# A change to a kernel

A Trainium2 kernel in Tile. Each change is traced through the code before it is run; then its result is given, and at the end why.

## The inputs

From the reference program:

~~~python
D_MODEL = 1024
BATCH = 1
SEQ = 512
DEPTH = 1
DEC_BATCH = 1
DEC_SEQ = 32
PAST_LEN = 256
CHUNK = 64
PLE_DIM = 256
EPS = 1e-6
NEG_INF = -1e30
N_HEADS_A = 16
HEAD_DIM_A = 64
ATT_WIDTH = N_HEADS_A * HEAD_DIM_A
LEFT_CHUNKS = 8
ATT_PAST = LEFT_CHUNKS * CHUNK
BAND = ATT_PAST + CHUNK
REL_CLIP = 128
SSM_EXPAND = 2
D_INNER = SSM_EXPAND * D_MODEL
SSM_HEAD_DIM = 64
N_HEADS_S = D_INNER // SSM_HEAD_DIM
N_GROUPS = 4
HEADS_PER_GROUP = N_HEADS_S // N_GROUPS
D_STATE = 128
SSM_CONV = 4
CONV_DIM = D_INNER + 2 * N_GROUPS * D_STATE
D_FF = 3 * D_MODEL
FFN_CONV = 3
IN_SIZES = (ATT_WIDTH, ATT_WIDTH, ATT_WIDTH, D_INNER, CONV_DIM, N_HEADS_S, 2 * D_MODEL)
N_IN = 3 * ATT_WIDTH + D_INNER + CONV_DIM + N_HEADS_S + 2 * D_MODEL
kernel_name = 'hybrid_streaming_band_attn_ssd_convffn_step'
~~~

The reference program's inputs, by name, type and shape:

~~~text
x_prompt: float32 [1, 512, 1024]
x_sample: float32 [1, 32, 1024]
cache_k: float32 [1, 1, 256, 16, 64]
cache_v: float32 [1, 1, 256, 16, 64]
state_ssm: float32 [1, 1, 32, 64, 128]
state_conv_ssm: float32 [1, 1, 3, 3072]
state_conv_ffn: float32 [1, 1, 2, 6144]
p_prompt: float32 [1, 1, 512, 256]
p_sample: float32 [1, 1, 32, 256]
g_mix: float32 [1, 1024]
w_in: float32 [1, 1024, 10272]
b_gate: float32 [1, 2048]
g_q: float32 [1, 64]
g_k: float32 [1, 64]
rel_bias: float32 [1, 16, 257]
conv_ssm_w: float32 [1, 4, 3072]
conv_ssm_b: float32 [1, 3072]
dt_bias: float32 [1, 32]
a_log: float32 [1, 32]
d_skip: float32 [1, 32]
g_ssm: float32 [1, 2048]
w_proj_a: float32 [1, 1024, 1024]
w_proj_b: float32 [1, 2048, 1024]
w_out: float32 [1, 1024, 1024]
g_ffn: float32 [1, 1024]
w_up: float32 [1, 1024, 6144]
ffn_conv_w: float32 [1, 3, 6144]
ffn_conv_b: float32 [1, 6144]
w_down: float32 [1, 3072, 1024]
g_ple: float32 [1, 1024]
w_ple_gate: float32 [1, 1024, 1024]
w_ple: float32 [1, 256, 1024]
~~~

## The kernel

This version passes the check below. Parts that the changes do not touch are left out, as marked.

~~~python
from collections import deque
from contextlib import ExitStack
import concourse.bass as bass
import concourse.tile as tile
from concourse import mybir
from concourse._compat import with_exitstack
from concourse.masks import make_identity
F32 = mybir.dt.float32
F32R = mybir.dt.float32r
AF = mybir.ActivationFunctionType
ALU = mybir.AluOpType
MUL, ADD, SUB, MAX, MIN = ALU.mult, ALU.add, ALU.subtract, ALU.max, ALU.min
D = 1024
SEQ = 512
SMP = 32
T = SEQ + SMP
HALF = T // 2
KD = 8
PAST = 256
NKS = PAST + SMP
NPAIR = 8
NG = 4
DFF = 3072
CONV = 3072
PLE = 256
EPS = 1e-6
NEG = -1e30
EROW = 640
XW = 3 + SEQ + 3 + SMP
UW = 2 + SEQ + 2 + SMP
C_Z, C_XS, C_B, C_C, C_DT, C_G = 3072, 5120, 7168, 7680, 8192, 8224
def dense_steps():
    def proj(g):
        return [("xbc", "B", g), ("xbc", "C", g)] + [("xbc", "x", i) for i in range(4 * g, 4 * g + 4)]
    def z(g):
        return [("z", i) for i in range(4 * g, 4 * g + 4)]
    def qkv(m):
        return [("qk", m, 0), ("qk", m, 1), ("v", m)]
# ... lines 39 to 48 left out
    def up(t):
        return [(n, i) for i in range(8 * t, 8 * t + 8) for n in ("ug", "uv")]
    def down(t):
        return [("down", t, m) for m in range(8)]
# ... lines 53 to 86 left out
def unit_order():
    return [u for st in dense_steps() for u in units_of(st)]
V_GMIX, V_GSSM, V_GFFN, V_GPLE = 0, 8, 24, 32
V_BG = 40
V_GQ, V_GK = 56, 57
V_DSK = 58
V_CW, V_CB = 74, 74 + 96
V_FW, V_FB = 194, 194 + 144
V_N = 386
@with_exitstack
def trunk(ctx: ExitStack, tc: tile.TileContext, a):
    nc = tc.nc
    V, S, G = nc.vector, nc.scalar, nc.gpsimd
    last_pe = [None]
    class Ordered:
        def _pin(self, ins):
            if last_pe[0] is not None:
                tc.add_manual_dep(ins.ins, last_pe[0].ins.name, ORDER, reason="order")
            last_pe[0] = ins
            return ins
        def matmul(self, *args, **kw):
            return self._pin(nc.tensor.matmul(*args, **kw))
        def transpose(self, *args, **kw):
            return self._pin(nc.tensor.transpose(*args, **kw))
    PE = Ordered()
    order = unit_order()
    LE = "natural_log_exp_and_others"
    ORDER = mybir.DependencyInfo(mybir.DependencyClass.NoSync, mybir.DependencyReason.DATA)
    const = ctx.enter_context(tc.tile_pool(name="const", bufs=1))
    wp = ctx.enter_context(tc.tile_pool(name="wp", bufs=1))
    ep = ctx.enter_context(tc.tile_pool(name="ep", bufs=1))
    pp = ctx.enter_context(tc.tile_pool(name="pp", bufs=1, space=bass.MemoryType.PSUM))
    dram = ctx.enter_context(tc.tile_pool(name="dram", bufs=1, space=bass.MemoryType.DRAM))
    tp = ctx.enter_context(tc.tile_pool(name="tp", bufs=1))
    sp_stack = ExitStack()
    pools = {"sp": sp_stack.enter_context(tc.tile_pool(name="sp", bufs=1))}
# ... lines 123 to 126 left out
    def slot(dt=F32, name="t", src=None):
        src = free_slots if src is None else src
        pool, i = src.popleft()
        t = pool.tile([128, T], dt, tag=f"t{i}", name=name, bufs=1)
        held[id(t)] = (t, pool, i, src)
        return t
    def done(*ts):
        for t in ts:
            _, pool, i, src = held.pop(id(t))
            src.append((pool, i))
    def eslot(name="e", dt=F32):
        return ep.tile([128, XW], dt, tag="e", name=name, bufs=6)
    def dps(name="dps"):
        return pp.tile([128, 2, 512], F32, tag="d", name=name, bufs=2)
    def sps(name="sps"):
        return pp.tile([128, 512], F32, tag="s", name=name, bufs=4)
    def spt(shape, tag, bufs):
        return pools["sp"].tile(shape, F32, tag=tag, name=tag, bufs=bufs)
    def h2(ap):
        return ap.rearrange("p (h f) -> p h f", f=HALF)
    def pv(ps, p0=0, p1=128):
        return ps[p0:p1, :, :HALF]
    def big(name):
        return const.tile([128, T], F32, tag=name, name=name)
    S.preload_act_table_set(LE)
    vec = const.tile([128, V_N], F32, name="vec")
    xt = []
    def load_x(k):
        t = slot(name="xin", src=qkv_slots)
        nc.sync.dma_start(t, a["xT"][:, k, :])
        xt.append(t)
    nc.sync.dma_start(vec[:, 0:V_BG], a["vec"][:, 0:V_BG])
    load_x(0)
    r0 = wp.tile([128, 2, 1024], F32, tag="wr", name="wr", bufs=2)
    for k, c0, c1 in ((1, 0, 256), (2, 256, 512), (4, 512, 1024)):
        for u in range(2):
            nc.sync.dma_start(r0[:, u, c0:c1], a["w"][0, :, u, c0:c1])
        while len(xt) <= k:
            load_x(len(xt))
    for k in range(5, KD):
        load_x(k)
    r1 = wp.tile([128, 2, 1024], F32, tag="wr", name="wr", bufs=2)
# ... lines 169 to 173 left out
    ctx_s = const.tile([128, 24, 3], F32, name="ctx_s")
    nc.sync.dma_start(ctx_s, a["ctx_s"])
    hb = const.tile([128, 2, 32], F32, name="hb")
    ctx_f = const.tile([128, 48, 2], F32, name="ctx_f")
    cso = const.tile([128, 24, 6], F32, name="cso")
    cfo = const.tile([128, 48, 4], F32, name="cfo")
# ... lines 180 to 189 left out
    PF = 1
    def load(j):
        if 2 * j < len(order) and j not in raws:
            r = wp.tile([128, 2, 1024], F32, tag="wr", name="wr", bufs=2)
            nc.sync.dma_start(r, a["w"][j])
            raws[j] = r
    def prep(u):
        if u >= len(order) or u in ready or u in used:
            return
        load(u // 2)
        r = raws[u // 2][:, u % 2, :]
        hi = wp.tile([128, 1024], F32R, tag="wh", name="wh", bufs=2)
        lo = wp.tile([128, 1024], F32R, tag="wl", name="wl", bufs=2)
# ... lines 203 to 209 left out
    def prep_part(u, r, c0, c1):
        hi, lo = ready[u]
        return (S.copy(hi[:, c0:c1], r[:, c0:c1]),
                V.tensor_tensor(lo[:, c0:c1], r[:, c0:c1], hi[:, c0:c1].bitcast(F32), op=SUB))
    class Joined:
        def __init__(self, *t):
            self.t = t
        def __getitem__(self, k):
            c0, c1 = k[1].start, k[1].stop
            return self.t[c0 // 512][k[0], c0 % 512 : c0 % 512 + c1 - c0]
    class Banks:
        def __init__(self, *t):
            self.t = t
        def __getitem__(self, k):
            return self.t[k[1]][k[0], k[2]]
    third = []
    def prep_third():
        third.extend(slot(F32R, n) for n in ("wh", "wh", "wl", "wl"))
        ready[2] = Joined(*third[:2]), Joined(*third[2:])
        return [prep_part(2, r1[:, 0, :], c, c + 512) for c in (0, 512)][-1]
    pos = [0]
    def next_unit(kind, k0, c0):
        u = pos[0]
        assert order[u] == (kind, k0, c0), (order[u], kind, k0, c0)
        pos[0] += 1
        for i in range(u, u + PF + 1):
            prep(i)
        used.add(u)
        return ready.pop(u)
    def mm3(ps, wh, wl, ah, al, first, last):
        for n, (w, x) in enumerate(((wh, ah), (wh, al), (wl, ah))):
            for h in range(2):
                PE.matmul(
                    ps[:, h, :HALF],
                    lhsT=w,
                    rhs=x[:, h * HALF : (h + 1) * HALF],
                    start=first and n == 0,
                    stop=last and n == 2,
                )
# ... lines 249 to 251 left out
    class Dense:
        def __init__(self):
            self.steps = dense_steps()
            self.i = 0
            self.count = 0
            self.cur = None
            self.later = []
# ... lines 259 to 271 left out
        def chunk(self):
# ... lines 273 to 286 left out
            else:
                wh, wl = c
            mm3(ps, wh, wl, *acts[n], n == 0, n == len(ch) - 1)
            self.count += 1
            if n + 1 < len(ch):
                self.cur = (ps, ch, acts, n + 1)
                return
# ... lines 294 to 296 left out
        def start(self):
            sts = self.steps[:3]
            pss = [dps() for _ in range(2)]
            ws = [next_unit(*units_of(st)[0]) for st in sts[:2]]
            pss.append(Banks(sps("dpa"), sps("dpb")))
            pos[0] += 1
            used.add(2)
            ws.append(ready.pop(2))
            seq = [(n, i) for n in range(KD) for i in range(2)] + [(n, 2) for n in range(KD)]
            for j, (n, i) in enumerate(seq):
                w = ws[i]
                o = 128 * n
                mm3(pss[i], w[0][:, o : o + 128], w[1][:, o : o + 128], *acts_of[sts[i][0]](sts[i])[n], n == 0,
# ... lines 310 to 315 left out
            for f in [xbc_evac(ps, *st[1:]) for st, ps in zip(sts, pss)]:
                f()
            self.defer(4, dt_product)
        def run(self, n):
            for _ in range(n):
                self.chunk()
        def until(self, st):
            e = self.steps.index(st)
            while self.i <= e:
                self.chunk()
        def defer(self, n, fn):
            self.later.append((self.count + n, fn))
    dense = Dense()
    def split(x):
        hi, lo = slot(F32R, "hi"), slot(F32R, "lo")
        S.copy(hi, x)
        V.tensor_tensor(lo, x, hi.bitcast(F32), op=SUB)
        return hi, lo
    last = []
    def split_g(x, g):
        hi, lo = slot(F32R, "hi"), slot(F32R, "lo")
        last[:] = (S.activation(hi, x, AF.Copy, scale=g),
                   V.scalar_tensor_tensor(lo, x, g, hi.bitcast(F32), op0=MUL, op1=SUB))
        return hi, lo
    def add_sq(acc, x, first, eng):
        if first:
            S.activation(acc, x, AF.Square)
        else:
            q = eslot("sq")
            S.activation(q[:, :T], x, AF.Square)
            eng.tensor_tensor(acc, acc, q[:, :T], op=ADD)
    def sum_parts(acc):
        hi, lo = eslot("ah", F32R), eslot("al", F32R)
        S.copy(hi[:, :T], acc)
        V.tensor_tensor(lo[:, :T], acc, hi[:, :T].bitcast(F32), op=SUB)
        return hi, lo
    def rstd_of(dst, acc, scale, after=None):
        pre = S.preload_act_table_set(LE) if after else None
        if after:
            tc.add_manual_dep(pre.ins, after[-1].ins.name, ORDER, reason="table")
        for h in range(2):
            sl = slice(h * HALF, (h + 1) * HALF)
            ps = sps("rps")
            if after:
                for n, part in enumerate(acc):
                    PE.matmul(ps[:, :HALF], lhsT=ones_r, rhs=part[:, sl], start=n == 0, stop=n == 1)
            else:
                PE.matmul(ps[:, :HALF], lhsT=ones, rhs=acc[:, sl], start=True, stop=True)
            ln = S.activation(dst[:, sl], ps[:, :HALF], AF.Ln, bias=eps, scale=scale)
            if pre is not None:
                tc.add_manual_dep(ln.ins, pre.ins.name, ORDER, reason="table")
            S.activation(dst[:, sl], dst[:, sl], AF.Exp, scale=-0.5)
    hx = []
    acc = big("acc")
    rw = [prep(u) for u in range(2)]
    for k in range(KD):
        hx.append(split_g(xt[k], vec[:, V_GMIX + k : V_GMIX + k + 1]))
        if k in (0, 1, 3):
            for u in range(2):
                part = prep_part(u, rw[u], (0, 256, 0, 512)[k], (256, 512, 0, 1024)[k])
        if k == 0:
            sq0 = S.activation(acc, xt[0], AF.Square)
            tc.add_manual_dep(sq0.ins, part[0].ins.name, ORDER, reason="order")
    last_w = prep_third()
    tc.add_manual_dep(last_w[0].ins, last[0].ins.name, ORDER, reason="order")
    nc.sync.dma_start(hb, a["hb"].unsqueeze(0).to_broadcast([128, 2, 32]))
    nc.sync.dma_start(ctx_f, a["ctx_f"])
    ones = const.tile([128, 128], F32, name="ones")
    G.memset(ones, 1.0)
    ident = const.tile([128, 128], F32, name="ident")
    make_identity(nc, ident)
    ones_r = const.tile([128, 128], F32R, name="ones_r")
    G.tensor_copy(ones_r, ones)
    bones = const.tile([128, 128], F32R, name="bones")
    G.memset(bones.bitcast(F32), 0.0)
    for j in range(0, 128, 64):
        G.tensor_copy(bones[j : j + 64, j : j + 64], ones[j : j + 64, j : j + 64])
    tri = const.tile([128, 128], F32, name="tri")
    G.affine_select(out=tri, in_=ones, pattern=[[1, 128]], compare_op=ALU.is_ge, fill=0.0,
                    base=0, channel_multiplier=-1)
    eps = const.tile([128, 1], F32, name="eps")
    G.memset(eps, EPS)
    for k in range(1, KD):
        q = eslot("sq")[:, :T]
        sq = S.activation(q, xt[k], AF.Square)
        add = V.tensor_tensor(acc, acc, q, op=ADD)
        tc.add_manual_dep(sq.ins, last_w[0].ins.name, ORDER, reason="order")
        tc.add_manual_dep(add.ins, last_w[1].ins.name, ORDER, reason="order")
    rstd = big("rstd")
    G.tensor_tensor(dtw.rearrange("p (k h) -> p k h", h=32), dtw.rearrange("p (k h) -> p k h", h=32),
                    vec[:, V_GMIX : V_GMIX + KD].unsqueeze(2).to_broadcast([128, KD, 32]), op=MUL)
    sel = const.tile([128, 32], F32, name="sel")
    for j in range(0, 128, 32):
        G.tensor_copy(sel[j : j + 32], ident[j : j + 32, j : j + 32])
    hv = const.tile([128, 138], F32, name="hv")
    hv0 = V.tensor_scalar(hv[:, 0:120], vec[:, V_CW : V_CW + 120], 0.5, None, op0=MUL)
    tc.add_manual_dep(hv0.ins, add.ins.name, ORDER, reason="order")
    V.tensor_scalar(hv[:, 120:136], vec[:, V_BG : V_BG + 16], 0.5, None, op0=MUL)
    V.tensor_scalar(hv[:, 136:137], vec[:, V_GQ : V_GQ + 1], -0.125, None, op0=MUL)
    gssm_h = const.tile([128, 16], F32, name="gssm_h")
    V.tensor_scalar(gssm_h, vec[:, V_GSSM : V_GSSM + 16], 0.5, None, op0=MUL)
    CH = 5
    tm = const.tile([128, 3, CH, 32], F32, name="tm")
    el = const.tile([128, CH, 32], F32, name="el")
    asc = dram.tile([CH, 32, 128], F32, name="asc")
    evec = dram.tile([16, EROW], F32, name="evec")
    bsc = [dram.tile([128, EROW], F32, name=f"bsc{h}", tag=f"bsc{h}") for h in range(16)]
    def dt_product():
        ps = [sps("dtp") for _ in range(2)]
        for h in range(2):
            for k in range(KD):
                j = 32 * (k % 4)
                PE.matmul(ps[h][j : j + 32, :HALF], lhsT=dtw[:, 32 * k : 32 * k + 32],
                          rhs=xt[k][:, h * HALF : (h + 1) * HALF], start=k < 4, stop=k >= 4)
        done(dtw_t, *xt)
        dtx = slot(name="dtx")
        for h in range(2):
            sl = slice(h * HALF, (h + 1) * HALF)
            V.tensor_tensor(dtx[:, sl], ps[h][:, :HALF], rstd[:, sl], op=MUL)
        dense.defer(6, lambda: dt_softplus(dtx))
    def dt_softplus(dtx):
        tps = sps("tps")
        for c in range(CH):
            q0, q1 = 128 * c, min(128 * c + 128, T)
            PE.matmul(tps[: q1 - q0, 32 * c : 32 * c + 32], lhsT=dtx[:, q0:q1], rhs=sel, start=True, stop=True)
        ws = [slot(name="dtt") for _ in range(2)]
        x, e, r, s2, p, ag = (w[:, 160 * i : 160 * i + 160].rearrange("p (c h) -> p c h", h=32)
                              for w in ws for i in range(3))
        G.memset(x[:, 4], 0.0)
        bb = hb[:, 0].unsqueeze(1)
        V.tensor_tensor(x[:, 0:4], tps[:, 0:128].rearrange("p (c h) -> p c h", h=32),
                        bb.to_broadcast([128, 4, 32]), op=ADD)
        V.tensor_tensor(x[:SMP, 4], tps[:SMP, 128:160], hb[:SMP, 0], op=ADD)
        S.activation(e, x, AF.Abs)
        S.activation(e, e, AF.Exp, scale=-1.0)
        V.tensor_scalar(r, e, 2.0, None, op0=ADD)
        V.reciprocal(r, r)
        V.tensor_tensor(e, e, r, op=MUL)
        V.tensor_tensor(s2, e, e, op=MUL)
        V.tensor_scalar(p, s2, 1.0 / 17, None, op0=MUL)
        for c in (15, 13, 11, 9, 7, 5, 3):
            V.scalar_tensor_tensor(p, p, 1.0 / c, s2, op0=ADD, op1=MUL)
        V.scalar_tensor_tensor(p, p, 1.0, e, op0=ADD, op1=MUL)
        V.tensor_scalar(x, x, 0.0, None, op0=MAX)
        dt = tm[:, 0]
        last_dt = V.scalar_tensor_tensor(dt, p, 2.0, x, op0=MUL, op1=ADD)
        ea = const.tile([128, 32], F32, name="ea")
        S.activation(ea, hb[:, 1], AF.Exp)
        V.scalar_tensor_tensor(ag, dt, -1.0, ea.unsqueeze(1).to_broadcast([128, CH, 32]), op0=MUL, op1=MUL)
        agf = ag.rearrange("p c h -> p (c h)")
        dense.defer(26, lambda: dt_sums(dtx, ws, r, dt, agf, last_dt))
    def dt_sums(dtx, ws, r, dt, agf, last_dt):
        cp = sps("cum")
        PE.matmul(cp[:, 0:128], lhsT=tri, rhs=agf[:, 0:128], start=True, stop=True)
        PE.matmul(cp[:SMP, 128:160], lhsT=tri[:SMP, :SMP], rhs=agf[:SMP, 128:160], start=True, stop=True)
        PE.matmul(cp[:, 160:288], lhsT=ones, rhs=agf[:, 0:128], start=True, stop=True)
        PE.matmul(cp[:, 288:320], lhsT=ones[:SMP], rhs=agf[:SMP, 128:160], start=True, stop=True)
        acs = tm[:, 1].rearrange("p c h -> p (c h)")
        V.tensor_copy(acs[:, 0:128], cp[:, 0:128])
        V.tensor_copy(acs[:SMP, 128:160], cp[:SMP, 128:160])
        S.activation(el.rearrange("p c h -> p (c h)"), cp[:, 160:320], AF.Exp)
        df = r.rearrange("p c h -> p (c h)")
        V.tensor_tensor(df[:, 0:128], cp[:, 160:288], acs[:, 0:128], op=SUB)
        V.tensor_tensor(df[:SMP, 128:160], cp[:SMP, 288:320], acs[:SMP, 128:160], op=SUB)
        dw = tm[:, 2].rearrange("p c h -> p (c h)")
        dtf = dt.rearrange("p c h -> p (c h)")
        for n, c0, c1 in ((128, 0, 128), (SMP, 128, 160)):
            S.activation(df[:n, c0:c1], df[:n, c0:c1], AF.Exp)
            V.tensor_tensor(dw[:n, c0:c1], df[:n, c0:c1], dtf[:n, c0:c1], op=MUL)
        fp = sps("acsf")
        for c in range(CH):
            n = min(128, T - 128 * c)
            o = 128 * c if c < 4 else 0
            t = fp if c < 4 else sps("acss")
            PE.matmul(t[:32, o : o + n], lhsT=agf[:n, 32 * c : 32 * c + 32], rhs=tri[:n, :n], start=True, stop=True)
        S.copy(dtx[0:32, 0:SEQ], fp[:32, 0:SEQ])
        S.copy(dtx[0:32, SEQ:T], t[:32, 0:SMP])
        nc.sync.dma_start(asc[0:4].rearrange("c h q -> h c q"),
                          dtx[0:32, 0:SEQ].rearrange("h (c q) -> h c q", q=128))
        nc.sync.dma_start(asc[4, :, 0:SMP], dtx[0:32, SEQ:T])
        done(dtx, *ws)
        dense.defer(4, lambda: bias_vector(last_dt))
    def bias_vector(last_dt):
        er, e0 = slot(name="er"), slot(name="e0")
        nc.sync.dma_start(er[0:16, 0:257], a["rb"])
        neg = V.tensor_scalar(er[0:16, 0:257], er[0:16, 0:257], -1.0, None, op0=MUL)
        tc.add_manual_dep(neg.ins, last_dt.ins.name, ORDER, reason="order")
        V.tensor_copy(e0[0:16, 0:383], er[0:16, 0:1].to_broadcast([16, 383]))
        nc.sync.dma_start(evec[:, 0:383], e0[0:16, 0:383])
        nc.sync.dma_start(evec[:, 383:EROW], er[0:16, 0:257])
        done(er, e0)
        for h in range(16):
            dense.defer(16 + 16 * h, lambda h=h: bias_rows(h))
    def bias_rows(h):
        nc.sync.dma_start(bsc[h], evec[h].unsqueeze(0).to_broadcast([128, EROW]))
    def toeplitz(h, n_part, off, n):
        b = bsc[h][0, off : off + n]
        return bass.AP(tensor=b.tensor, offset=b.offset, ap=[[EROW - 1, n_part], [1, n]])
    def evac_ext(ps, ext, n):
        V.tensor_tensor(ext[:, n : n + HALF], ps[:, 0, :HALF], rstd[:, 0:HALF], op=MUL)
        r = SEQ - HALF
        V.tensor_tensor(ext[:, n + HALF : n + SEQ], ps[:, 1, :r], rstd[:, HALF:SEQ], op=MUL)
        V.tensor_tensor(ext[:, 2 * n + SEQ : 2 * n + T], ps[:, 1, r:HALF], rstd[:, SEQ:T], op=MUL)
    xs = [None] * 16
    bc = {}
    tanhs = []
    def ep_xbc(ps, kind, i):
        xbc_evac(ps, kind, i)()
    def xbc_evac(ps, kind, i):
        if kind == "x":
            ti, dst = i, slot(name="xs")
            xs[i] = dst
        else:
            ti = (16 if kind == "B" else 20) + i
            dst = spt([128, T], "bc", 4)
            bc[kind, i] = dst
        ext = eslot("ext")
        G.memset(ext[:, 0:3], 0.0)
        G.tensor_copy(ext[:, 3 + SEQ : 6 + SEQ], ctx_s[:, ti, :])
        evac_ext(ps, ext, 3)
        G.tensor_copy(cso[:, ti, 0:3], ext[:, SEQ : SEQ + 3])
        G.tensor_copy(cso[:, ti, 3:6], ext[:, XW - 3 : XW])
        return lambda: xbc_conv(ext, ti, dst)
    def xbc_conv(ext, ti, dst):
        n = XW - 3
        y = eslot("cv")
        S.activation(y[:, :n], ext[:, 0:n], AF.Identity, scale=hv[:, ti : ti + 1],
                     bias=hv[:, 96 + ti : 97 + ti])
        for j in range(1, 4):
            V.scalar_tensor_tensor(y[:, :n], ext[:, j : j + n], hv[:, 24 * j + ti : 24 * j + ti + 1],
                                   y[:, :n], op0=MUL, op1=ADD)
        th = eslot("th")
        tanhs.append(S.activation(th[:, :n], y[:, :n], AF.Tanh))
        V.scalar_tensor_tensor(dst[:, 0:SEQ], th[:, 0:SEQ], 1.0, y[:, 0:SEQ], op0=ADD, op1=MUL)
        V.scalar_tensor_tensor(dst[:, SEQ:T], th[:, SEQ + 3 : n], 1.0, y[:, SEQ + 3 : n], op0=ADD, op1=MUL)
    def half_tile(name, dt=F32):
        return pools["sp"].tile([128, 4, 128], dt, tag="c", name=name, bufs=14)
    state = {}
    ssd_done = set()
    def ssd_a(g, c):
        q0 = 128 * c
        Q = 128 if c < 4 else SMP
        tk = slice(q0, q0 + Q)
        b, cc = bc["B", g], bc["C", g]
        if c == 4:
            hst = spt([128, 512], "h", 4)
            nc.sync.dma_start(hst, a["hT"][:, 512 * g : 512 * g + 512])
            state[g, "s"] = hst
        inter = c != 0
        sm = sps("cbt")
        PE.matmul(sm[:Q, 0:Q], lhsT=b[:, tk], rhs=cc[:, tk], start=True, stop=True)
        PE.transpose(sm[:Q, 128:256], b[:, tk], ident)
        cbm = sm[:, 0:128]
        V.tensor_tensor(cbm[:Q, :Q], cbm[:Q, :Q], tri[:Q, :Q], op=MUL)
        bt = spt([128, 128], "bt", 2)
        S.copy(bt[:Q], sm[:Q, 128:256])
        xp = sps("xst")
        for i in range(4):
            PE.transpose(xp[:Q, 128 * i : 128 * i + 128], xs[4 * g + i][:, tk], ident)
        dx = half_tile("dx")
        wj = half_tile("wj")
        xv = xp.rearrange("p (h f) -> p h f", f=64)
        for dst, i in ((dx, 0), (wj, 2)):
            V.tensor_tensor(dst.rearrange("p a (b f) -> p (a b) f", f=64)[:Q], xv[:Q],
                            tm[:Q, i, c, 8 * g : 8 * g + 8].unsqueeze(2).to_broadcast([Q, 8, 64]), op=MUL)
        dxf = dx.rearrange("p a b -> p (a b)")
        ms, cps = [], []
        H = 4 if c < 4 else 8
        for h0 in range(0, 8, H):
            ab = half_tile("ab").rearrange("p a b -> p (a b)")[:, 0 : H * Q].rearrange("p (h q) -> p h q", q=Q)
            src = asc[c, 8 * g + h0 : 8 * g + h0 + H, 0:Q]
            nc.sync.dma_start(ab, src.unsqueeze(0).to_broadcast([128, H, Q]))
            m = half_tile("m").rearrange("p a b -> p (a b)")[:Q, 0 : H * Q].rearrange("p (h q) -> p h q", q=Q)
            if c < 4:
                for i in range(H):
                    hd = 8 * g + h0 + i
                    S.activation(m[:, i], ab[:Q, i], AF.Relu, scale=-1.0, bias=tm[:Q, 1, c, hd : hd + 1])
            else:
                V.tensor_tensor(m, ab[:Q], tm[:Q, 1, c, 8 * g : 8 * g + 8].unsqueeze(2).to_broadcast([Q, H, Q]),
                                op=SUB)
                S.activation(m, m, AF.Relu, scale=-1.0)
            S.activation(m, m, AF.Exp, scale=-1.0)
            V.tensor_tensor(m, m, cbm[:Q, :Q].unsqueeze(1).to_broadcast([Q, H, Q]), op=MUL)
            ms += [m[:, i] for i in range(H)]
            if inter:
                S.activation(ab, ab, AF.Exp)
                G.tensor_tensor(ab, ab, cc[:, tk].unsqueeze(1).to_broadcast([128, H, Q]), op=MUL)
                cps += [ab[:, i] for i in range(H)]
        return g, c, dxf, bt, wj, ms, cps
    def ssd_b(parts):
        yps = []
        for g, c, dxf, bt, wj, ms, cps in parts:
            Q = 128 if c < 4 else SMP
            hst = state[g, "s"] if c == 4 else state.get(g)
            yp = sps("yps")
            yps.append(yp)
            def heads(lhs, k, rhs, first, last):
                for hd in hds:
                    start = first and (c < 4 or hd < 2)
                    stop = last and (c < 4 or hd >= 6)
                    p0 = 64 * (hd % 2)
                    PE.matmul(yp[p0 : p0 + 64, 128 * (hd // 2) : 128 * (hd // 2) + Q],
                              lhsT=lhs[:k, 64 * hd : 64 * hd + 64], rhs=rhs[hd], start=start, stop=stop)
            for hds in ([range(8)] if c == 4 else [range(h, h + 2) for h in range(0, 8, 2)]):
                heads(dxf, Q, ms, True, c == 0)
                if c != 0:
                    heads(hst, 128, cps, False, True)
        for (g, c, *_), yp in zip(parts, yps):
            q0 = 128 * c
            Q = 128 if c < 4 else SMP
            tk = slice(q0, q0 + Q)
            for i in range(4):
                x_ = xs[4 * g + i]
                V.scalar_tensor_tensor(x_[:, tk], x_[:, tk], vec[:, V_DSK + 4 * g + i : V_DSK + 4 * g + i + 1],
                                       yp[:, 128 * i : 128 * i + Q], op0=MUL, op1=ADD)
        for g, c, dxf, bt, wj, ms, cps in parts:
            Q = 128 if c < 4 else SMP
            hst = state[g, "s"] if c == 4 else state.get(g)
            st = sps("st")
            PE.matmul(st, lhsT=bt[:Q], rhs=wj.rearrange("p a b -> p (a b)")[:Q], start=True, stop=True)
            hn = spt([128, 512], "h", 4)
            if c != 0:
                G.tensor_tensor(hn.rearrange("p (h f) -> p h f", f=64), hst.rearrange("p (h f) -> p h f", f=64),
                                el[:, c, 8 * g : 8 * g + 8].unsqueeze(2).to_broadcast([128, 8, 64]), op=MUL)
                V.tensor_tensor(hn, hn, st, op=ADD)
            else:
                S.copy(hn, st)
            if c == 4:
                nc.sync.dma_start(a["o_hs"][:, 512 * g : 512 * g + 512], hn)
            else:
                state[g] = hn
                ssd_done.add((g, c))
                if c == 3:
                    nc.sync.dma_start(a["o_hp"][:, 512 * g : 512 * g + 512], hn)
    ssq = acc
    def ep_z(ps, i):
        assert (i // 4, 3) in ssd_done
        z = eslot("z")
        V.tensor_tensor(h2(z[:, :T]), pv(ps), h2(rstd), op=MUL)
        th = eslot("zt")
        tanhs.append(S.activation(th[:, :T], z[:, :T], AF.Tanh, scale=0.5))
        V.scalar_tensor_tensor(z[:, :T], th[:, :T], 1.0, z[:, :T], op0=ADD, op1=MUL)
        V.tensor_tensor(xs[i], xs[i], z[:, :T], op=MUL)
        add_sq(ssq, xs[i], i == 0, G)
    qk = {}
    table = []
    def do_logexp():
        pre = S.preload_act_table_set(LE)
        for t in tanhs:
            tc.add_manual_dep(pre.ins, t.ins.name, ORDER, reason="table")
        table.append(pre)
    def ep_qk(ps, m, s):
        r = eslot("qr")
        V.tensor_tensor(h2(r[:, :T]), pv(ps), h2(rstd), op=MUL)
        sq = eslot("qs")
        S.activation(sq[:, :T], r[:, :T], AF.Square)
        hi, lo = eslot("qh", F32R), eslot("ql", F32R)
        S.copy(hi[:, :T], sq[:, :T])
        G.tensor_tensor(lo[:, :T], sq[:, :T], hi[:, :T].bitcast(F32), op=SUB)
        t = slot(name="qk", src=qkv_slots)
        dense.defer(6 if pools.get("ap") else 9, lambda: qk_norm(m, s, r, hi, lo, t))
    def qk_norm(m, s, r, hi, lo, t):
        sq = eslot("qs")
        for h in range(2):
            sl = slice(h * HALF, (h + 1) * HALF)
            ps2 = sps("qn")
            PE.matmul(ps2[:, :HALF], lhsT=bones, rhs=hi[:, sl], start=True, stop=False)
            PE.matmul(ps2[:, :HALF], lhsT=bones, rhs=lo[:, sl], start=False, stop=True)
            ln = S.activation(sq[:, sl], ps2[:, :HALF], AF.Ln, bias=eps, scale=1.0 / 64)
            tc.add_manual_dep(ln.ins, table[-1].ins.name, ORDER, reason="table")
        S.activation(sq[:, :T], sq[:, :T], AF.Exp, scale=-0.5)
        gg = hv[:, 136:137] if s == 0 else vec[:, V_GK : V_GK + 1]
        V.scalar_tensor_tensor(t, r[:, :T], gg, sq[:, :T], op0=MUL, op1=MUL)
        qk["qk"[s], m] = t
        if s == 1:
            nc.sync.dma_start(a["o_k"][m], t)
    def ep_v(ps, m):
        v = eslot("v")
        V.tensor_tensor(h2(v[:, :T]), pv(ps), h2(rstd), op=MUL)
        nc.sync.dma_start(a["o_v"][m], v[:, :T])
        dense.defer(3, lambda: v_transpose(m, v))
    def v_transpose(m, v):
        ps2 = sps("vt")
        for c in range(4):
            PE.transpose(ps2[:, 128 * c : 128 * c + 128], v[:, 128 * c : 128 * c + 128], ident)
        vt = slot(name="vt", src=qkv_slots)
        S.copy(vt[:, 0:512], ps2)
        ps3 = sps("vs")
        PE.transpose(ps3[:SMP, 0:128], v[:, SEQ:T], ident)
        vs = const.tile([SMP, 128], F32, tag="vs", name="vs", bufs=3)
        S.copy(vs, ps3[:SMP, 0:128])
        qk["v", m] = vt
        qk["s", m] = vs
    def apt(shape, tag, bufs):
        return pools["ap"].tile(shape, F32, tag=tag, name=tag, bufs=bufs)
    def softmax(P, L, B, n):
        nm, sm, rs = (apt([128, 1], "sm", 16) for _ in range(3))
        V.tensor_tensor_reduce(out=P, in0=L, in1=B, scale=1.0, scalar=3e38, op0=ADD, op1=MIN,
                               accum_out=nm[:n])
        S.activation(P, P, AF.Exp, scale=-1.0, bias=nm[:n], accum_out=sm[:n])
        V.reciprocal(rs[:n], sm[:n])
        V.tensor_scalar(P, P, rs[:n], None, op0=MUL)
    att = {}
    bias = {}
    def att_load(m):
        if m not in att:
            att[m] = slot(name="at", src=at_slots)
        if m % 2 == 0:
            bs = qk["bs", m] = apt([128, NKS], "bs", 1)
            for p in range(2):
                ck = qk["ck", m + p] = apt([128, PAST], "ck", 2)
                nc.sync.dma_start(ck, a["ck"][m + p])
                cv = qk["cv", m + p] = apt([128, 2, 128], "cv", 2)
                nc.sync.dma_start(cv, a["cv"][m + p])
            for j in range(4):
# ... lines 731 to 738 left out
    def lo_tiles():
        for hi in range(2):
            t = pools["ap"].tile([128, 512], F32R, tag=f"klz{hi}", name=f"klz{hi}", bufs=1)
            G.memset(t.bitcast(F32), 0.0)
            klz.append(t)
    def stack(m, hi):
        q, k = qk["q", m], qk["k", m]
        def st(n, tag):
            return pools["ap"].tile([128, n], F32R, tag=tag, name=tag, bufs=1)
# ... lines 748 to 757 left out
    def att_a(m, i):
        q, k = qk["q", m], qk["k", m]
        if i < 0:
            L = sps("Ls")
# ... lines 762 to 767 left out
            P = apt([128, NKS], "Ps", 1)
# ... lines 769 to 773 left out
        for hi in range(2):
            L = sps("L")
# ... lines 776 to 779 left out
        for hi in range(2):
            P = apt([128, 512], "P", 4)
# ... lines 782 to 784 left out
    def att_b(m, i, Ps):
        if i < 0:
            P = Ps[0]
# ... lines 788 to 805 left out
    def att_c(parts):
        O = sps("O")
        for m, i, pts in parts:
            if i < 0:
                pt = pts[0]
# ... lines 811 to 823 left out
            for j in range(i + 1):
                for hi in range(2):
                    p0 = 64 * hi
                    PE.matmul(O[p0 : p0 + 64, q0 : q0 + 128], lhsT=vt[:, 128 * j + p0 : 128 * j + p0 + 64],
                              rhs=pts[hi][:, 128 * j : 128 * j + 128], start=j == 0, stop=j == i)
        m, i, _ = parts[-1]
        S.copy(att[m][:, 128 * i - 128 : 128 * i + 128], O[:, 0:256])
        if parts[0][1] < 0:
            for w in range(2):
                if m + w not in att:
# ... lines 834 to 837 left out
    def do_ssd_end():
        nc.sync.dma_start(a["o_cs"], cso)
        sp_stack.close()
        atp = ctx.enter_context(tc.tile_pool(name="atp", bufs=1, reuse_waits="tile"))
        at_slots.extend((atp, i) for i in range(41, 49))
        pools["stack"] = ExitStack()
        pools["ap"] = pools["stack"].enter_context(tc.tile_pool(name="ap", bufs=1, reuse_waits="tile"))
    rs = []
    def do_att_end():
        pools["stack"].close()
        tp2 = ctx.enter_context(tc.tile_pool(name="tp2", bufs=1, reuse_waits="tile"))
        free_slots.extend(qkv_slots)
        qkv_slots.clear()
        free_slots.extend((tp2, i) for i in range(49, 62))
    gate = {}
    def ep_gate(ps, m, i):
        t = slot(name="g", src=qkv_slots if qkv_slots else free_slots)
        held[id(t)] = held[id(t)][:3] + (free_slots,)
        V.tensor_tensor(h2(t), pv(ps), h2(rstd), op=MUL)
        tanhs.append(S.activation(t, t, AF.Tanh, scale=0.5, bias=hv[:, 120 + 8 * i + m : 121 + 8 * i + m]))
        gate[i, m] = t
        if i == 1:
            V.scalar_tensor_tensor(t, t, 1.0, rs[0], op0=ADD, op1=MUL)
            if m == 7:
                for p in hx:
                    done(*p)
                done(rs[0])
    ah = []
    def acts_pa(st):
        if st[1] == 0:
            for j in range(8):
                held[id(att[j])] = held[id(att[j])][:3] + (free_slots,)
                ah.append(split(att[j]))
                done(att[j])
        return ah
    def ep_pa(ps, m):
        t = gate[0, m]
        V.scalar_tensor_tensor(h2(t), h2(t), 1.0, pv(ps), op0=ADD, op1=MUL)
        if m == 7:
            for p in ah:
                done(*p)
            rs.append(slot(name="rssm"))
            sp2 = sum_parts(ssq)
            dense.defer(4, lambda: rstd_of(rs[0], sp2, 0.25 / 2048, tanhs))
    yh = []
    def acts_pb(st):
        if st[1] == 0:
            for i in range(16):
                yh.append(split_g(xs[i], gssm_h[:, i : i + 1]))
                held[id(xs[i])] = held[id(xs[i])][:3] + (free_slots,)
                done(xs[i])
        return yh
    mh = []
    def ep_pb(ps, m):
        t = gate[1, m]
        V.tensor_tensor(h2(t), h2(t), pv(ps), op=MUL)
        V.tensor_tensor(t, t, gate[0, m], op=ADD)
        hi, lo = slot(F32R, "mh"), slot(F32R, "ml")
        S.activation(hi, t, AF.Copy, scale=0.5)
        V.scalar_tensor_tensor(lo, t, 0.5, hi.bitcast(F32), op0=MUL, op1=SUB)
        mh.append((hi, lo))
        done(t, gate[0, m])
        if m == 7:
            for p in yh:
                done(*p)
    x = []
    xh = []
    def acts_out(st):
        if st[1] == 0:
            for j in range(8):
                t = slot(name="x")
                nc.sync.dma_start(t, a["xT"][:, j, :])
                x.append(t)
        return mh
    def ep_out(ps, m):
        V.tensor_tensor(h2(x[m]), h2(x[m]), pv(ps), op=ADD)
        xh.append(split_g(x[m], vec[:, V_GFFN + m : V_GFFN + m + 1]))
        add_sq(acc, x[m], m == 0, V)
        if m == 7:
            for p in mh:
                done(*p)
            sp2 = sum_parts(acc)
            dense.defer(7, lambda: rstd_of(rstd, sp2, 1.0 / D, tanhs))
    def conv_up(ps, i):
        ext = eslot("uext")
# ... lines 923 to 935 left out
    mid = {}
    gelus = []
    def ep_ug(ps, i):
        n = UW - 2
        yg = mid[i] = conv_up(ps, i)
        gelus.append(S.activation(yg[:, :n], yg[:, :n], AF.Gelu_apprx_tanh))
    def ep_uv(ps, i):
        n = UW - 2
        yg = mid[i]
        yv = conv_up(ps, i + 24)
        me = eslot("me")
        V.tensor_tensor(me[:, 0:SEQ], yg[:, 0:SEQ], yv[:, 0:SEQ], op=MUL)
        V.tensor_tensor(me[:, SEQ:T], yg[:, SEQ + 2 : n], yv[:, SEQ + 2 : n], op=MUL)
        mid[i] = split(me[:, :T])
        if i == 23:
            for p in xh:
                done(*p)
            for k in range(2):
                t = slot(name="pt")
                nc.sync.dma_start(t, a["pT"][:, k, :])
                pt_raw.append(t)
            nc.sync.dma_start(a["o_cf"], cfo)
    xp = []
    def ep_down(ps, t, m):
        V.tensor_tensor(h2(x[m]), h2(x[m]), pv(ps), op=ADD)
        if t == 2:
            xp.append(split_g(x[m], vec[:, V_GPLE + m : V_GPLE + m + 1]))
            add_sq(acc, x[m], m == 0, V)
        if m == 7:
            for i in range(8 * t, 8 * t + 8):
                done(*mid[i])
    pt_raw = []
    ph = []
    pw = []
    def acts_pw(st):
        if st[1] == 0:
            for t in pt_raw:
                ph.append(split(t))
                done(t)
        return ph
    parts = []
    def ep_pw(ps, m):
        t = slot(name="pw")
        S.copy(h2(t), pv(ps))
        pw.append(t)
        if m == 0:
            parts.append(sum_parts(acc))
        if m == 7:
            dense.defer(4, lambda: rstd_of(rstd, parts[0], 1.0 / D, gelus))
    def ep_final(ps, m):
        t = eslot("pg")
        V.tensor_tensor(h2(t[:, :T]), pv(ps), h2(rstd), op=MUL)
        S.activation(t[:, :T], t[:, :T], AF.Tanh, scale=0.5)
        V.scalar_tensor_tensor(t[:, :T], t[:, :T], 1.0, pw[m], op0=ADD, op1=MUL)
        V.scalar_tensor_tensor(x[m], t[:, :T], 0.5, x[m], op0=MUL, op1=ADD)
        nc.sync.dma_start(a["o_y"][m], x[m])
    def last_gate():
        t, m = eslot("pg"), 7
        pss = [sps("gps") for _ in range(2)]
        w = next_unit(*units_of(("gate", m))[0])
        for h in range(2):
            sl = slice(h * HALF, (h + 1) * HALF)
            for n in range(KD):
                wh, wl = (v[:, 128 * n : 128 * n + 128] for v in w)
                for i, (l, r) in enumerate(((wh, xp[n][0]), (wh, xp[n][1]), (wl, xp[n][0]))):
                    PE.matmul(pss[h][:, :HALF], lhsT=l, rhs=r[:, sl], start=n == i == 0,
                              stop=n == KD - 1 and i == 2)
            V.tensor_tensor(t[:, sl], pss[h][:, :HALF], rstd[:, sl], op=MUL)
            S.activation(t[:, sl], t[:, sl], AF.Tanh, scale=0.5)
            V.scalar_tensor_tensor(t[:, sl], t[:, sl], 1.0, pw[m][:, sl], op0=ADD, op1=MUL)
            V.scalar_tensor_tensor(x[m][:, sl], t[:, sl], 0.5, x[m][:, sl], op0=MUL, op1=ADD)
            nc.sync.dma_start(a["o_y"][m][:, sl], x[m][:, sl])
    for k in ("xbc", "z", "qk", "v", "ga", "gb"):
        acts_of[k] = lambda st: hx
    for k in ("ug", "uv"):
        acts_of[k] = lambda st: xh
    acts_of.update({
        "pa": acts_pa, "pb": acts_pb, "out": acts_out, "pw": acts_pw, "gate": lambda st: xp,
        "down": lambda st: [mid[8 * st[1] + i] for i in range(8)],
    })
    epilogue.update({
        "xbc": ep_xbc, "z": ep_z, "qk": ep_qk, "v": ep_v,
        "ga": lambda ps, m: ep_gate(ps, m, 0), "gb": lambda ps, m: ep_gate(ps, m, 1),
        "pa": ep_pa, "pb": ep_pb, "out": ep_out, "ug": ep_ug, "uv": ep_uv, "down": ep_down,
        "pw": ep_pw, "gate": ep_final,
    })
    dense.start()
    dense.until(("xbc", "x", 3))
    dense.run(6)
    dense.run(16)
    prev = None
    for n in range(16):
        g, c = divmod(n, 4)
        nxt = [ssd_a(g, i) for i in ((4, 0), (1,), (2,), (3,))[c]]
        fa, fb = ((10, 9), (8, 8), (8, 7), (8, 7))[c]
        dense.run(fa)
        if prev is not None:
            ssd_b(prev)
        prev = nxt
        dense.run(fb)
        if n == 11:
            for m in (0, 3):
                dense.later.append((8 * dense.steps.index(("qk", m, 0)), do_logexp))
    ssd_b(prev)
    do_ssd_end()
    FILL = {(0, -1): (2, 2), (0, 0): (3, 1), (0, 1): (1, 3), (0, 2): (2, 3), (0, 3): (2, 4),
            (1, 0): (4, 3), (1, 1): (3, 4), (1, 2): (4, 3), (1, 3): (1, 3)}
    cs = []
    todo = [(m, i) for m in range(NPAIR) for i in range(-1 + m % 2, 4)]
    prev = None
    lo_tiles()
    att_load(0)
    stack(0, 0)
    stack(0, 1)
    dense.run(11)
    for st in todo + [None]:
        if st is not None:
            if st[1] == 1 and st[0] + 1 < NPAIR:
                att_load(st[0] + 1)
            nxt = st + (att_a(*st),)
            if st[1] == 3 and st[0] + 1 < NPAIR:
                stack(st[0] + 1, 0)
                stack(st[0] + 1, 1)
        fa, fb = FILL[prev[0] % 2, prev[1]] if prev else FILL[0, -1]
        if prev is not None and prev[0] >= 6:
            fb += 1
        dense.run(fa)
        if prev is not None:
            pts = att_b(*prev)
            dense.run(fb)
            cs.append((prev[0], prev[1], pts))
            if prev[1] in (1, 3):
                att_c(cs)
                cs = []
        prev = nxt
    do_att_end()
    while dense.i < len(dense.steps) - 1:
        dense.chunk()
    last_gate()
    assert pos[0] == len(order)
def pack(inp):
    import numpy as np
    f = {k: np.asarray(v) for k, v in inp.items()}
    w = {k: f[k][0] for k in ("w_in", "w_proj_a", "w_proj_b", "w_out", "w_up", "w_down", "w_ple_gate", "w_ple")}
    units = []
    for kind, k0, c0 in unit_order():
        if kind == "w_ple":
            b = w[kind][:, c0 : c0 + 512].reshape(2, 128, 4, 128).transpose(1, 2, 0, 3)
        else:
            b = w[kind][128 * k0 : 128 * k0 + 1024, c0 : c0 + 128].reshape(8, 128, 128).transpose(1, 0, 2)
        units.append(b.reshape(128, 1024))
    wu = np.stack(units).reshape(-1, 2, 128, 1024).transpose(0, 2, 1, 3)
    def feat(t, n):
        return t.reshape(n, 128).T
    def toks(p, s, n):
        return np.concatenate([p, s], 0).T.reshape(n, 128, T).transpose(1, 0, 2)
    cw = f["conv_ssm_w"][0]
    fw = f["ffn_conv_w"][0]
    vec = np.concatenate(
        [feat(f["g_mix"][0], 8), feat(f["g_ssm"][0], 16), feat(f["g_ffn"][0], 8), feat(f["g_ple"][0], 8),
         feat(f["b_gate"][0], 16), np.tile(f["g_q"][0], 2)[:, None], np.tile(f["g_k"][0], 2)[:, None],
         feat(np.repeat(f["d_skip"][0], 64), 16)]
        + [feat(cw[i], 24) for i in range(4)] + [feat(f["conv_ssm_b"][0], 24)]
        + [feat(fw[i], 48) for i in range(3)] + [feat(f["ffn_conv_b"][0], 48)], 1)
    assert vec.shape[1] == V_N
    ck, cv = f["cache_k"][0, 0], f["cache_v"][0, 0]
    out = {
        "w": wu,
        "vec": vec,
        "xT": toks(f["x_prompt"][0], f["x_sample"][0], 8),
        "pT": toks(f["p_prompt"][0, 0], f["p_sample"][0, 0], 2),
        "w_dt": w["w_in"][:, C_DT : C_DT + 32].reshape(8, 128, 32).transpose(1, 0, 2),
        "hb": np.stack([f["dt_bias"][0], f["a_log"][0]]),
        "ctx_s": f["state_conv_ssm"][0, 0].T.reshape(24, 128, 3).transpose(1, 0, 2),
        "ctx_f": f["state_conv_ffn"][0, 0].T.reshape(48, 128, 2).transpose(1, 0, 2),
        "rb": f["rel_bias"][0][:, ::-1],
        "hT": f["state_ssm"][0, 0].reshape(2048, 128).T,
        "ck": ck.reshape(PAST, 1024).T.reshape(8, 128, PAST),
        "cv": cv.reshape(2, 128, 8, 128).transpose(2, 1, 0, 3),
    }
    return {k: np.ascontiguousarray(v) for k, v in out.items()}
_OUTS = {
    "o_y": (8, 128, T), "o_k": (8, 128, T), "o_v": (8, 128, T), "o_hp": (128, 2048), "o_hs": (128, 2048),
    "o_cs": (128, 24, 6), "o_cf": (128, 48, 4),
}
def unpack(r):
    import numpy as np
    def tok(t):
        return t.transpose(2, 0, 1).reshape(T, 1024)
    y, k, v = tok(r["o_y"]), tok(r["o_k"]), tok(r["o_v"])
    hp, hs = (r[n].T.reshape(1, 1, 32, 64, 128) for n in ("o_hp", "o_hs"))
    cs = r["o_cs"].transpose(2, 1, 0).reshape(6, 3072)
    cf = r["o_cf"].transpose(2, 1, 0).reshape(4, 6144)
    out = (y[None, :SEQ], y[None, SEQ:],
           k[:SEQ].reshape(1, 1, SEQ, 16, 64), v[:SEQ].reshape(1, 1, SEQ, 16, 64), hp,
           cs[None, None, :3], cf[None, None, :2],
           k[SEQ:].reshape(1, 1, SMP, 16, 64), v[SEQ:].reshape(1, 1, SMP, 16, 64), hs,
           cs[None, None, 3:], cf[None, None, 2:])
    return tuple(np.ascontiguousarray(t) for t in out)
def kernel(**inputs):
    import concourse.bacc as _bacc
    import concourse.tile as _tile
    from concourse.bass_utils import run_bass_kernel_spmd as _run
    nc = _bacc.Bacc("TRN2", target_bir_lowering=False, num_devices=1)
    packed = pack(inputs)
    arrays, aps = {}, {}
    for name, arr in packed.items():
        arrays["in_" + name] = arr
        aps[name] = nc.dram_tensor("in_" + name, arr.shape, mybir.dt.from_np(arr.dtype), kind="ExternalInput").ap()
    for name, shape in _OUTS.items():
        aps[name] = nc.dram_tensor("out_" + name, shape, F32, kind="ExternalOutput").ap()
# ... lines 1147 to 1151 left out
~~~

## The check

Each version is built for the chip and then run in the instruction-level simulator with its race detector on. The run must end, and the outputs must be finite and agree with the reference within bounds. A version can fail by a data race, a semaphore race, a deadlock, NaN or inf, wrong values, a read of memory that it has not written, or a refusal by the build. The simulator fills memory that was never written with NaN and refuses most reads of bytes that still belong to an earlier tile. Tile gives a tile its slot at its first write; tiles of one tag take their slots in the order in which the code first writes them, while other ready work may be reordered; a deadlock over slots is found when the kernel is built. The race detector takes semaphore waits and drains, with what follows from them, as order. Queue order serves between TensorE's matmuls and transposes, except in the row-tile case below; on another engine it does not order a compute instruction's write after an earlier compute instruction's read, whatever the distance. It also counts as data races, when nothing orders them, two engines on one PSUM bank and 32-partition quadrant, reads included; two matmuls from different row tiles of one tiling mode into one bank and quadrant; and two Pool instructions in which different Q7 cores both read or both write the same 16 partitions, the cores being counted from each operand's start partition. A wait on an engine's compute instruction covers its earlier compute instructions. Most reads of SBUF or PSUM bytes last written under another tensor's name are refused, padding included.

## Change 1, to the kernel above

~~~diff
--- before.py
+++ after.py
@@ -463,7 +463,7 @@
         S.activation(ea, hb[:, 1], AF.Exp)
         V.scalar_tensor_tensor(ag, dt, -1.0, ea.unsqueeze(1).to_broadcast([128, CH, 32]), op0=MUL, op1=MUL)
         agf = ag.rearrange("p c h -> p (c h)")
-        dense.defer(26, lambda: dt_sums(dtx, ws, r, dt, agf, last_dt))
+        dense.defer(30, lambda: dt_sums(dtx, ws, r, dt, agf, last_dt))
     def dt_sums(dtx, ws, r, dt, agf, last_dt):
         cp = sps("cum")
         PE.matmul(cp[:, 0:128], lhsT=tri, rhs=agf[:, 0:128], start=True, stop=True)
@@ -628,6 +628,8 @@
                 x_ = xs[4 * g + i]
                 V.scalar_tensor_tensor(x_[:, tk], x_[:, tk], vec[:, V_DSK + 4 * g + i : V_DSK + 4 * g + i + 1],
                                        yp[:, 128 * i : 128 * i + Q], op0=MUL, op1=ADD)
+        if len(parts) > 1:
+            dense.run(3)
         for g, c, dxf, bt, wj, ms, cps in parts:
             Q = 128 if c < 4 else SMP
             hst = state[g, "s"] if c == 4 else state.get(g)
@@ -1032,13 +1034,13 @@
         if prev is not None:
             ssd_b(prev)
         prev = nxt
-        dense.run(fb)
+        dense.run(fb - 3 if c == 1 else fb)
         if n == 11:
             for m in (0, 3):
                 dense.later.append((8 * dense.steps.index(("qk", m, 0)), do_logexp))
     ssd_b(prev)
     do_ssd_end()
-    FILL = {(0, -1): (2, 2), (0, 0): (3, 1), (0, 1): (1, 3), (0, 2): (2, 3), (0, 3): (2, 4),
+    FILL = {(0, -1): (2, 2), (0, 0): (3, 1), (0, 1): (1, 3), (0, 2): (3, 4), (0, 3): (2, 2),
             (1, 0): (4, 3), (1, 1): (3, 4), (1, 2): (4, 3), (1, 3): (1, 3)}
     cs = []
     todo = [(m, i) for m in range(NPAIR) for i in range(-1 + m % 2, 4)]
~~~

### Trace

1. The diff, hunk by hunk.
 - `dense.defer(26, ...)` becomes `defer(30, ...)`: `dt_sums` runs 4 chunks later, and with it `bias_vector` and the sixteen `bias_rows`. This touches `tm`, `el`, `asc`, `evec`, `bsc`, three `s` PSUM tiles and slots `dtx`, `ws`, `er`, `e0`.
 - `ssd_b` runs 3 dense chunks between the `yp` evacuation and the `st` matmuls when two parts are given.
 - The main loop runs `fb - 3` chunks at c == 1.
 - `FILL[(0, 2)]` goes from (2, 3) to (3, 4), and `FILL[(0, 3)]` from (2, 4) to (2, 2).

2. Does `dt_sums` still precede `ssd_a(0, ...)`, which reads `tm[:Q, i, c, ...]` and `asc[c, ...]`? Counting chunks after `start`, `dt_product` runs at 4, `dt_softplus` at 10 and `dt_sums` at 40 (formerly 36). The chunks before the SSD loop are `until(("xbc", "x", 3))`, three steps of 8 = 24, then 6 + 16, giving 46. Since 40 < 46, `tm[:, 1]`, `tm[:, 2]`, `el` and `asc` are written in code order before their first read.

3. `bias_vector` moves to 44. `bias_rows(h)` runs at 60 + 16h, so h = 0 at 60, h = 7 at 172 and h = 15 at 300. `att_load(0)` comes after 46 + 4·(19 + 16 + 15 + 15) = 306. Even the last `bsc` row write precedes any Toeplitz read, by 6 chunks. The body of `att_load` is partly left out, but nothing in it can come before 306.

4. Do slots run out while `dtx` and `ws` are held 4 chunks longer? Their release moves from 36 to 40, and `bias_vector` takes two slots at 44 and returns them at once. `ep_z` asserts finished SSD work, so the steps after x3 cannot be z. `proj(1)` would give B1 to 32, C1 to 40 and x4 to 48. B and C write `spt(..., "bc", 4)`, not slots. The next `slot(name="xs")` is at about 48, after both releases. The step list is partly left out, so this rests on `proj`. In PSUM, `dt_sums` needs `cum`, `fp` and `acss`, three of four `s` tiles, each evacuated by plain copies.

5. The three inserted chunks: `ssd_b` gets two parts only from `(4, 0)`, consumed at c == 1. There 8 + 3 + 5 = 16 chunks replace 8 + 8, so every later `ssd_a` and `ssd_b` sits at its old count. `fb - 3` is 5, never negative. The argument `parts` shadows the outer list, and `dense.run` does not touch it.

6. Can the chunks deadlock on slots? `bt` has bufs 2, both held by parts (4, 0), and `ssd_a(g, 1)` has already asked for a third. Its `S.copy(bt[:Q], sm[:Q, 128:256])` waits for the first `st` matmul, which now lies behind 3 more chunks in the pinned PE order. One `s` tile, `sm`, stays held meanwhile. Both `yp` tiles are freed by the `scalar_tensor_tensor` loop before the chunks, leaving three. The chunks use `d` tiles. Counting the 24 chunks of `start`, the windows are 97–100, 162–165, 227–230 and 292–295. None holds a multiple of 8, so no step ends inside. If an epilogue lagged a chunk, it would need `e` tiles and V/S/G work, none of which waits on `bt`. `st` then gets its tile, and the copy is released.

7. Can the chunks disturb what `st` reads? `bt`, `wj`, `hst` and `el` are not written by any dense epilogue. `z` epilogues write only `xs[i]` of groups in `ssd_done`, while `hn` tiles keep their order in tag `h`. The `x_` update is already emitted. Tile orders the rest across engines.

8. FILL: the even pair gave 2 + 3 + 2 + 4 = 11 and now gives 3 + 4 + 2 + 2 = 11. From prev = (m, 2), the counts run +1 at `att_b`, +2 after fb, +2 at `att_b(m, 3)` and +0 before `att_c` of (m, 2), (m, 3). For m = 6 the extra `fb += 1` falls equally. `stack(m + 1, ...)` is called before that fa, so its count is unchanged, and `att_load(m + 2)` comes after the sum is restored.

9. Does being 2 chunks ahead empty `qkv_slots` by a pop before a release? Inputs only appear earlier, so no missing key arises. Releases in `att_c` or `stack` stay at the old count; only a pop moving across a release in `att_b` or in `att_a(m + 1, 0)` would matter. Those bodies are partly left out and nothing printed shows such a release. `vs` (bufs 3) is filled by count-based `v_transpose` and is subject to the same small shift; its reader for i < 0 is unmoved.

10. PSUM in that window: `L` tiles are emptied by the softmax emitted inside `att_a`, and `qn`/`vt` tiles by their own deferred function. None of these tiles waits across the moved chunks on later PE work.

11. Weighing: totals are preserved and each deadline holds. The riskiest new access is the `st` matmul behind three dense chunks while the `bt` copy waits; the `yp` evacuation before `dense.run(3)` closes it. The residual risk lies in slot recycling in unseen attention lines. The forecast is a pass.

Verdict before the run: it passes the check (chance of passing: 84 in 100).

### Result

The version passed the check. It also gave the right result on a Trainium2 chip.

## Why change 1 passed

A near version read memory that it had not written, or went out of bounds:

~~~text
RuntimeError: Attempt to read data for sbuf tensor tm_243 (id: 66) accessed memory that's uninitialized
~~~

From that version to this one:

~~~diff
--- before.py
+++ after.py
@@ -433,5 +433,5 @@
             sl = slice(h * HALF, (h + 1) * HALF)
             V.tensor_tensor(dtx[:, sl], ps[h][:, :HALF], rstd[:, sl], op=MUL)
-        dense.defer(8, lambda: dt_softplus(dtx))
+        dense.defer(6, lambda: dt_softplus(dtx))
     def dt_softplus(dtx):
         tps = sps("tps")
@@ -464,5 +464,5 @@
         V.scalar_tensor_tensor(ag, dt, -1.0, ea.unsqueeze(1).to_broadcast([128, CH, 32]), op0=MUL, op1=MUL)
         agf = ag.rearrange("p c h -> p (c h)")
-        dense.defer(34, lambda: dt_sums(dtx, ws, r, dt, agf, last_dt))
+        dense.defer(30, lambda: dt_sums(dtx, ws, r, dt, agf, last_dt))
     def dt_sums(dtx, ws, r, dt, agf, last_dt):
         cp = sps("cum")
~~~

`ssd_a(0, 4)`, the first SSD call, reads `tm[:Q, i, c, ...]` for i = 0 and 2 and then `tm[:Q, 1, c, ...]`. Index 0 is written in `dt_softplus`; 1 and 2 (`acs`, `dw`) are written only in `dt_sums`. Between `start` and that call stand `until(("xbc", "x", 3))`, `run(6)` and `run(16)`: 24 + 6 + 16 = 46 chunks. Here `dt_sums` is due at 4 + 6 + 30 = 40, six chunks earlier, so its writes come first in code order and Tile can order the reads behind them.

The near version was due at 4 + 8 + 34 = 46. Its message names `tm_243` as uninitialized. Likely work due at 46 runs only when the next chunk is called, after `ssd_a(0, 4)`; the body of `chunk` is left out. The message does not name the reading instruction; `wj`, from index 2, is the likely first. The deciding rule comes from code and message: a deferred writer must be called before its reader is traced.

The three chunks inside `ssd_b` are paid back by `fb - 3`, and the FILL sums stay 11, so later counts hold.

The trace in hindsight. Step 2 decided it: 40 < 46, on exactly the lines where the near version failed.

Step 7 is false in "`z` epilogues write only `xs[i]`": `add_sq(ssq, xs[i], i == 0, G)` also writes `ssq`, which is harmless because `st` does not read it. Other counts recompute: 306 and 300 in step 3, windows from 97, 162, 227 and 292 in step 6.

Step 4 is false in "each evacuated by plain copies": `fp` and `acss` are, but `cum` is also read by an `AF.Exp` activation and by two `SUB` operations. This is harmless, since those readers are all emitted inside `dt_sums`.

Step 6 leaves out tag `c`: parts (4, 0) take 10 of 14 tiles and `ssd_a(g, 1)` wants 6 more; the `heads` matmuls before `dense.run(3)` free enough.

Steps 9 and 10 rest on left-out attention lines, step 4 partly on the left-out step list. The pass settles their doubts about slots and PSUM.

To carry over. When a deferral that fills a table is lengthened, add up every delay on the chain and compare the sum with the chunks run before the first reader; a sum equal to that count was already too late here.
